# A change to a kernel

A Trainium2 kernel in raw Bass. Each change is traced through the code before it is run; then its result is given, and at the end why.

## The inputs

From the reference program:

~~~python
D_MODEL = 1024
BATCH = 1
SEQ = 512
DEPTH = 2
N_META = 16
D_MIX = D_MODEL
ATTN_WIDTH = D_MIX // 2
CONV_CH = D_MIX - ATTN_WIDTH
N_ATTN_HEADS = 4
V_HEAD_DIM = ATTN_WIDTH // N_ATTN_HEADS
HEAD_DIM = V_HEAD_DIM // 2
QK_WIDTH = N_ATTN_HEADS * 2 * HEAD_DIM
IN_WIDTH = 2 * QK_WIDTH + ATTN_WIDTH + 2 * CONV_CH
CONV_WIDTH = 31
D_FF = -(-8 * D_MODEL // (3 * 256)) * 256
ROPE_THETA = 10000.0
Q_BLOCK = 128
NORM_EPS = 1e-5
DEPTH_2 = 1
DN_HEADS = 8
DN_HEAD_DIM = 128
DN_W = DN_HEADS * DN_HEAD_DIM
DN_CONV = 4
DN_CHUNK = 64
NSA_HEADS = 16
NSA_GROUPS = 4
NSA_REP = NSA_HEADS // NSA_GROUPS
NSA_HEAD_DIM = 64
NSA_W = NSA_HEADS * NSA_HEAD_DIM
NSA_KV_W = NSA_GROUPS * NSA_HEAD_DIM
CMP_LEN = 32
CMP_STRIDE = 16
CMP_HIDDEN = 2 * NSA_HEAD_DIM
SLC_LEN = 64
SLC_TOPK = 8
WINDOW = 256
ATT_QBLK = 128
SLC_QBLK = 64
D_FF_2 = 4 * D_MODEL
IN_WIDTH_2 = 4 * DN_W + 2 * DN_HEADS + NSA_W + 6 * NSA_KV_W + 3 * NSA_HEADS + 2 * D_MODEL
EPS = 1e-6
NEG = -1e30
FORCE = 1e9
def setup_inputs(seed=0):
    out = dict(first_inputs(seed))
    for name, value in second_inputs(seed + 1).items():
        if name != "x":
            out[name + "_2"] = value
    return out
def setup_inputs(seed=0):
    import zlib
    import numpy as np
    out = dict(_drawn_inputs(seed))
    spreads = {}
    factors = {'b_glu': 3.426,
     'conv_ln_g': 3.503,
     'conv_ln_b': 3.98,
     'lam_q1': 3.204,
     'subln_g': 3.186,
     'norm_mix_2': 4.225,
     'dn_out_norm_2': 8.0,
     'nsa_q_norm_2': 26.397,
     'nsa_k_norm_cmp_2': 64.0,
     'nsa_k_norm_slc_2': 41.985,
     'nsa_k_norm_win_2': 43.698,
     'cmp_pos_k_2': 8.0,
     'cmp_pos_v_2': 28.416,
     'norm_mlp_2': 12.164,
     'norm2_g': 2.799}
    for name, (base, spread) in spreads.items():
        noise = np.random.default_rng([zlib.crc32(name.encode()), seed]).standard_normal(out[name].shape)
        drawn = base * np.exp(spread * noise) if base else spread * noise
        out[name] = __import__('jax').numpy.asarray(drawn.astype(out[name].dtype))
    for name, factor in factors.items():
        out[name] = (out[name] * factor).astype(out[name].dtype)
    return out
~~~

## The kernel

This version passes the check below. Parts that the changes do not touch are left out, as marked.

~~~python
import math
from contextlib import ExitStack
import numpy as np
import concourse.bass as bass
from concourse import mybir
F32 = mybir.dt.float32
F32R = mybir.dt.float32r
ALU = mybir.AluOpType
ACT = mybir.ActivationFunctionType
AX = mybir.AxisListType
ds = bass.ds
P = 128
D = 1024
KD = D // P
# ... lines 15 to 21 left out
DEPTH = 2
# ... lines 23 to 42 left out
def first_constants():
# ... lines 44 to 52 left out
    return {
# ... lines 54 to 59 left out
        "eps6": np.full((P, 1), 1e-6, np.float32),
# ... lines 61 to 82 left out
HG = 4
# ... lines 84 to 123 left out
def hybrid_blocks(nc, A, table1, table2, out):
# ... lines 125 to 127 left out
    with ExitStack() as ctx:
# ... lines 129 to 139 left out
        ident, rot, cos, sin, causal, eps5, eps6, lam_init, lam_rest = (
            const1[:, a:a + n] for a, n in tab1.values())
        ones = keep("ones", [P, 2])
# ... lines 143 to 152 left out
        rms = keep("rms", [P, 32])
        rstd = keep("rstd", [P, 32])
# ... lines 155 to 171 left out
        x_tok = put("x_tok", [P, 4, D], work)
        meta_tok = put("meta_tok", [N_META, D], work + 16 * D)
        rows_vec = put("rows_vec", [111, P], work + 20 * D)
        rows_conv = put("rows_conv", [TAPS * 4, DEPTH, P], work + 20 * D + 512)
        rows_dn = put("rows_dn", [P, P], work + 20 * D + 1536)
        rows_first = put("rows_first", [KD, P], work + 20 * D + 2048)
        first_sq = put("first_sq", [P, KD, T1], work + 20 * D + 3072)
# ... lines 179 to 243 left out
        mlp_sum = put("mlp_sum", [P, SEQ], tmp + 8192)
# ... lines 245 to 301 left out
        y_tok = put("y_tok", [P, NT2, D], tmp)
        x2_dram = nc.dram_tensor("x2_dram", (P, KD, SEQ), F32, kind="Internal").ap()
        gate_dram = nc.dram_tensor("gate_dram", (2 * KD, P, SEQ), F32, kind="Internal").ap()
        ps = ctx.enter_context(nc.psum_tensor("ps", [P, 8, 512], F32))
# ... lines 306 to 321 left out
        sq_ready = sem("sq_ready")
        sq_dve = sem("sq_dve")
        sums_done = sem("sums_done")
        rms_ready = sem("rms_ready")
        rstd_ready = sem("rstd_ready")
        rows_ready = sem("rows_ready")
# ... lines 328 to 463 left out
        Q0, M0, X0 = DEPTH * 26, 2 * DEPTH, DEPTH
# ... lines 465 to 497 left out
        def wide(x, shape, axis):
            return x.unsqueeze(axis).to_broadcast(shape)
# ... lines 500 to 538 left out
        VEC = {"norm1": 0, "norm2": 8, "a_bias": 16, "gate_bias": 20, "conv_b": 24, "ln_g": 28,
# ... lines 540 to 542 left out
        def _(sp):
# ... lines 544 to 548 left out
            sp.dma_start(x_tok[:, :, 512:D], x_rows[:, :, 512:D]).then_inc(setup_in, 16)
# ... lines 550 to 649 left out
        def _(pe):
# ... lines 651 to 655 left out
            def row_sums(idx):
                pe.wait_ge(sq_dve, idx + 1)
                for a, w in ((0, 512), (512, LAST)):
                    last = nc.tensor.matmul(ln_rows_at[:, a:a + w], ones[:, 0:1].to_broadcast([P, P]),
                                            square_sum[:, a:a + w], start=True, stop=True)
                last.then_inc(sums_done, 1)
            def spread(col, at, rows):
                for t in range(NT1):
                    p0, n = tok_tile(t)
                    last = nc.tensor.matmul(rows[:, p0:p0 + n], col[:, at + t:at + t + 1].to_broadcast([P, P]),
# ... lines 666 to 686 left out
            for pair in range(2):
                for l in range(DEPTH):
                    q, k = (vec_cols[0:64, LAM + 4 * pair + 2 * i + l:LAM + 4 * pair + 2 * i + l + 1] for i in range(2))
                    last = nc.tensor.matmul(ps[:, 7, P + 2 * pair + l:P + 2 * pair + l + 1], q.to_broadcast([64, P]), k,
                                            start=True, stop=True)
            last.then_inc(lam_step, 1)
            for l in range(DEPTH):
                first = l * PANELS_L
                def glu_pair(n, glu_at, hn_at, p=0, idx=None, adds=None, parts=HALVES):
                    for s in range(2):
# ... lines 697 to 710 left out
                        for j, oc, a, w, count in parts:
# ... lines 712 to 715 left out
                            if idx is not None and s and j >= 2:
                                pe.wait_ge(rms_ready, idx + 1)
# ... lines 718 to 724 left out
                def value_columns():
                    pe.wait_ge(gate_scaled, l * GLUS + 8)
                    pe.wait_ge(rstd_ready, l * 2 + 1)
                    for t in range(NT1):
                        p0, n = tok_tile(t)
                        last = nc.tensor.matmul(ps[0:n, 3, t:t + 1], rstd_rows[0:1, p0:p0 + n], ones[0:1, 0:1],
# ... lines 731 to 778 left out
                def conv_mean_rows():
                    pe.wait_ge(conv_done, l * 3 + 3)
                    pe.wait_ge(taps_added, l * GROUPS1 + GROUPS1)
                    for c in range(4):
                        for a, w in ((0, 512), (512, LAST)):
                            last = nc.tensor.matmul(ln_rows_at[:, a:a + w], ones[:, 0:1].to_broadcast([P, P]),
# ... lines 785 to 787 left out
                def conv_square_rows():
                    pe.wait_ge(ln_sq, l + 1)
                    pe.wait_ge(rope_done, l * KD + KD)
                    for a, w in ((0, 512), (512, LAST)):
                        last = nc.tensor.matmul(ln_rows_at[:, a:a + w], ones[:, 0:1].to_broadcast([P, P]),
# ... lines 793 to 893 left out
                def head_sums1(hd):
                    pe.wait_ge(sub_sq, l * 4 + (hd + 1))
                    for t in range(NT1):
                        c = NT1 * hd + t
                        last = nc.tensor.matmul(ps[:, 4, c:c + 1], sq[:, hd % 2, P * t:P * t + P], ones[:, 0:1],
                                                start=False, stop=True, skip_group_check=True)
                    last.then_inc(sub_stat, 1)
                def head_rows1(hd):
# ... lines 902 to 905 left out
                    spread(rstd, NT1 * hd, line[:, 1024 * (hd % 2):1024 * (hd % 2) + T1]).then_inc(sub_rows, 1)
# ... lines 907 to 959 left out
            def norm_sums(x, at):
                for t in range(NT2):
                    last = nc.tensor.matmul(ps[:, 6, at + t:at + t + 1], x[:, tile(t)], ones[:, 0:1], start=True, stop=True)
                return last
            def spread2(col, at, bank):
                for t in range(NT2):
                    last = nc.tensor.matmul(ps[:, bank, tile(t)], col[:, at + t:at + t + 1].to_broadcast([P, P]), ident,
                                            start=True, stop=True)
                return last
            def column_sums(c, at, bank=6):
                for t in range(NT2):
                    last = nc.tensor.matmul(ps[:, bank, at + t:at + t + 1], sq[:, c % 2, tile(t)], ones[:, 0:1],
# ... lines 972 to 977 left out
            pe.wait_ge(sq_dve, M0 + 1)
            norm_sums(square_sum[:, N_META:T1], 0)
            norm_sums(gained_sum[:, N_META:T1], NT2).then_inc(sums_done, 1)
            pe.wait_ge(rms_ready, M0 + 1)
            spread2(rstd, 12, 4).then_inc(rows_ready, 1)
            spread2(rstd, 8, 5).then_inc(rows_ready, 1)
            pe.wait_ge(w_split, N0 + 3)
            pe.wait_ge(ws_ready, 1)
            for k in range(KD):
                pe.wait_ge(hn_ready, (M0 + 1) * KD + k + 1)
# ... lines 988 to 1008 left out
            for c in range(24):
# ... lines 1010 to 1019 left out
                if c == 6:
# ... lines 1021 to 1024 left out
                    nc.tensor.matmul(ps[:, 6, 2 * NC:4 * NC], ones[:, 0:1].to_broadcast([P, P]), g_half.rearrange(flat),
# ... lines 1026 to 1190 left out
            def key_rows_of(m):
                if m >= 2:
                    pe.wait_ge(n_scaled, m - 1)
                for t in range(NT2):
                    for i in range(2):
                        c = 2 * (NT2 * m + t) + i
                        last = nc.tensor.matmul(ps[HD * i:HD * (i + 1), 4 + m % 2, tile(t)],
                                                n_rstd[:, c:c + 1].to_broadcast([P, HD]), ident, start=True, stop=True)
# ... lines 1199 to 1237 left out
            nc.tensor.matmul(ps[:, 5, 0:P], n_rstd[:, 96:97].to_broadcast([P, P]), ident, start=True, stop=True
# ... lines 1239 to 1337 left out
                    last = nc.tensor.matmul(out_sums()[:, tile(a)], vc[:, g, tile(a)], pc_t, start=False, stop=True,
                                            skip_group_check=True)
                last.then_inc(pv2_done, 1)
            def gate_fill(f, chunks):
                pn = PN_GATE + f // 2
                if chunks[0] == 0:
                    if f % 2 == 0:
                        pe.wait_ge(w_split, N0 + pn + 3)
                    if f:
                        pe.wait_ge(gate_copied, f)
                    else:
                        pe.wait_ge(nsa_copied, 24)
                for k in chunks:
                    last = product(ps[:, 7, :], pn % 2, k, f % 2, hx(hn_hi, k, 0, SEQ), hx(hn_lo, k, 0, SEQ),
                                   k == 0, k == KD - 1)
                if chunks[-1] == KD - 1:
                    last.then_inc(products_done, 1)
            value_fill(16)
            head_sums(11)
            pe.wait_ge(nsa_copied, 16)
            pe.wait_ge(n_scaled, 4)
            selected_scores(0)
            value_fill(17)
            value_fill(18)
            window_scores(0)
            for f in range(19, 24):
                value_fill(f)
            pe.wait_ge(nsa_copied, 24)
            for u in range(UNITS):
                if u + 1 < UNITS:
                    selected_scores(u + 1)
                selected_out(u)
                gate_fill(u, range(1, 2))
                window_out(u)
                gate_fill(u, range(4, KD))
            def first_mixed(chunks):
                for k in chunks:
                    pe.wait_ge(o_ready, k + 1)
                    for n in range(2):
                        last = product(ps[:, n, :], PN_MDN % 2, k, n, odn_hi[:, k, :], odn_lo[:, k, :], k == 0, k == KD - 1)
                        if k == KD - 1:
                            last.then_inc(products_done, 1)
            pe.wait_ge(w_split, N0 + PN_MDN + 3)
            first_mixed(range(KD))
            pe.wait_ge(gate_copied, UNITS)
            pe.wait_ge(o_taken, UNITS)
            pe.wait_ge(p_t_ready, len(turn_no))
            for m, (pn, hi, lo) in enumerate(((PN_MDN, odn_hi, odn_lo), (PN_MNS, nq_hi, nq_lo))):
                for c in range(0 if m else 2, KD):
                    if c % 2 == 0:
                        pe.wait_ge(w_split, N0 + pn + c // 2 + 3)
                    if c == 0:
                        pe.wait_ge(o_ready, KD * m + KD)
                    if m:
                        pe.wait_ge(merged_part, c + 1)
                    fill(c, (pn + c // 2) % 2, c % 2, hi.rearrange(flat), lo.rearrange(flat))
            pe.wait_ge(merged_part, 16)
            for f in range(KD):
                if f % 2 == 0:
                    pe.wait_ge(w_split, N0 + PN_WO + f // 2 + 3)
                for k in range(KD):
                    if f == 0:
                        pe.wait_ge(merged_ready, k + 1)
                    last = product(ps[:, f, :], f // 2 % 2, k, f % 2, hx(hn_hi, k, 0, SEQ), hx(hn_lo, k, 0, SEQ),
# ... lines 1402 to 1410 stand in the diff
                for f in range(2):
                    last = product(ps[:, f, :], 0, k, f, hx(hn_hi, k, 0, SEQ), hx(hn_lo, k, 0, SEQ), k == 0, k == KD - 1)
                    if k == KD - 1:
                        last.then_inc(products_done, 1)
            pe.wait_ge(w_split, N0 + PN_UP[0] + 4)
            for f in range(2, 4):
                pe.wait_ge(relu_sq_ready, f + 1)
                fill(f, 1, f % 2, hn_hi, hn_lo)
            for part in range(2):
                with pe.Fori(1 - part, 4) as i:
                    for f in range(4):
                        if f % 2 == 0:
                            pe.wait_ge(w_split, i * 2 + (N0 + PN_UP[part] + f // 2 + 3))
                        if part:
                            pe.wait_ge(x2_added, KD + f + 1)
                        pe.wait_ge(relu_sq_ready, i * 4 + (16 * part + f + 1))
                        fill(f, f // 2, f % 2, hn_hi, hn_lo)
                def down(slot, kf, c, kk, first=False):
                    w0 = D * kk + P * c
                    x_hi = f_hi[:, kf, :].rearrange(flat)
                    x_lo = f_lo[:, kf, :].rearrange(flat)
                    for j, (w, x) in enumerate(((whi, x_hi), (whi, x_lo), (wlo, x_hi))):
                        last = nc.tensor.matmul(ps[:, c, :], w[:, slot, w0:w0 + P], x,
                                                start=(first and j == 0), stop=False, skip_group_check=True)
                    return last
                if part:
                    pe.wait_ge(x2_added, 2 * KD)
                first_panel = N0 + PN_DN[part]
                pe.wait_ge(f_ready, 16 * part + 4 + 2)
                pe.wait_ge(w_split, first_panel + 3)
                for kk in range(2):
                    for c in (4, 5, 6, 7, 0, 1, 2, 3):
                        if kk == 0 and c < 4:
                            pe.wait_ge(relu_sq_ready, 16 * part + 16 + c + 1)
                        last = down(0, slice(kk, kk + 1), c, kk, kk == 0)
                last.then_inc(products_done, 1)
                pe.wait_ge(w_split, first_panel + 4)
                for kk in range(2):
                    for c in range(KD):
                        last = down(1, slice(2 + kk, 3 + kk), c, kk)
                last.then_inc(products_done, 1)
                pe.wait_ge(f_ready, 16 * part + 16 + 2)
                with pe.Fori(1, 3) as i:
                    for s in range(2):
                        pe.wait_ge(w_split, i * 2 + (first_panel + s + 3))
                        for kk in range(2):
                            for c in range(KD):
                                last = down(s, ds(i * 4 + (2 * s + kk), 1), c, kk)
                        last.then_inc(products_done, 1)
                pe.wait_ge(w_split, first_panel + 6 + 3)
                for kk in range(2):
                    for c in range(KD):
                        last = down(0, slice(12 + kk, 13 + kk), c, kk)
                last.then_inc(products_done, 1)
                def turned_back(c):
                    pe.wait_ge(x2_added, 2 * KD + c + 1)
                    for t in range(NT2):
                        last = nc.tensor.transpose(ps[:, c, tile(t)], x2[:, c, tile(t)], ident)
                    last.then_inc(y_turned, 1)
                pe.wait_ge(w_split, first_panel + 7 + 3)
                for c in range(KD):
                    for kk in range(2):
                        last = down(1, slice(14 + kk, 15 + kk), c, kk)
                    last.then_inc(products_done, 1)
# ... lines 1475 to 1479 left out
        def _(act):
# ... lines 1481 to 1513 left out
            def norm(idx):
                nc.scalar.preload_act_table_set("natural_log_exp_and_others")
                act.wait_ge(sums_done, idx + 1)
                nc.scalar.activation(rstd_rows, ln_rows_at, ACT.Ln, bias=eps5, scale=1.0 / D).then_inc(rms_ready, 1)
                act.drain()
                nc.scalar.activation(rstd_rows, rstd_rows, ACT.Exp, scale=-0.5).then_inc(rstd_ready, 1)
            upper(0, 0, None)
            for c in range(KD):
# ... lines 1522 to 1525 left out
                if c == 5:
                    act.wait_ge(lam_step, 1)
                    nc.scalar.activation(lam_exp, ps[:, 7, P:P + 2 * DEPTH], ACT.Exp).then_inc(lam_step, 1)
# ... lines 1529 to 1540 left out
            for l in range(DEPTH):
# ... lines 1542 to 1544 left out
                nc.scalar.preload_act_table(ACT.Sigmoid)
                def tap_products(j):
# ... lines 1547 to 1553 left out
                    for m in range(GROUP):
                        tap = EARLY + GROUP * i + m
                        last = nc.scalar.activation(tap_prod[:, m, :], z[:, 0, tap:tap + T1], ACT.Copy,
                                                    scale=lay_conv[:, 4 * tap:4 * tap + 1])
                    last.then_inc(taps_ready, 1)
                for p in range(2):
                    for j in range(4):
                        act.wait_ge(gate_scaled, l * GLUS + (4 * p + j + 1))
                        nc.scalar.activation(glu_gate[:, j, :], glu_gate[:, j, :], ACT.Sigmoid,
                                             bias=lay[:, VEC["gate_bias"] + 2 * p + j // 2:][:, 0:1]
                                             ).then_inc(gate_act, 1)
                    upper(use0 + (p + 1), 0, ev + (EV_GLU + 8 * p + 4))
                    if p == 1:
                        act.wait_ge(v_cols, l * 2 + 1)
                        nc.scalar.copy(rstd[:, 0:4], ps[:, 3, 0:4])
                        nc.scalar.copy(rstd[0:LAST, 4:5], ps[0:LAST, 3, 4:5])
# ... lines 1570 to 1573 left out
                for j in range(2):
                    for t in range(NT1):
                        n = tok_tile(t)[1]
                        act.wait_ge(products_done, ev + (EV_V + f + 1))
                        nc.scalar.activation(v_tok[0:n, t, PW * j:PW * (j + 1)], ps[0:n, qkv_bank(f), 0:PW], ACT.Copy,
                                             scale=rstd[0:n, t:t + 1]).then_inc(qkv_copied, 1)
# ... lines 1580 to 1582 left out
                for j in range(4):
                    for oc in range(2):
                        for half in range(2):
                            act.wait_ge(products_done, ev + (EV_V + f + 1))
                            nc.scalar.activation(qk_raw[:, 4 * (j % 2) + 2 * (j // 2) + oc, HALF * half:HALF * (half + 1)],
                                                 ps[:, qkv_bank(f), 0:HALF], ACT.Copy, scale=1.0 if j % 2 else 0.125
# ... lines 1589 to 1592 left out
                def exponentials(u):
# ... lines 1594 to 1600 left out
                    for c in range(2):
                        top = neg_top[:, u % 2, c:c + 1]
                        if u == TAIL:
                            nc.scalar.activation(probs4[:, 0, c, 0:512], s[:, c, :], ACT.Exp, bias=top,
                                                 accum_out=tail_mass[:, 0, c:c + 1])
                            last = nc.scalar.activation(probs4[:, 0, c, 512:T1], ps[:, 6, LAST * c:LAST * (c + 1)], ACT.Exp,
                                                        bias=top, accum_out=tail_mass[:, 1, c:c + 1])
                        else:
                            at = NT1 * hd + t
                            last = nc.scalar.activation(probs4[:, u % 2, c, 0:P * (t + 1)], s[:, c, :], ACT.Exp, bias=top,
# ... lines 1611 to 1633 left out
                nc.scalar.preload_act_table_set("natural_log_exp_and_others")
                exponentials(0)
                for u in range(UNITS1):
# ... lines 1637 to 1641 left out
                    if u == 0:
                        act.wait_ge(ln_mean_rows, l + 1)
                        nc.scalar.activation(mean_sb, ln_rows_at, ACT.Copy, scale=1.0 / 512).then_inc(ln_mean_copied, 1)
                    if u == 6:
                        act.wait_ge(ln_stat, l + 1)
                        nc.scalar.activation(ln_rows_at, ln_rows_at, ACT.Ln, bias=eps5, scale=1.0 / 512)
                        act.drain()
                        nc.scalar.activation(ln_rows_at, ln_rows_at, ACT.Exp, scale=-0.5).then_inc(ln_rms, 1)
                    if u == 8:
                        for c in range(4):
                            act.wait_ge(ln_t, l * 4 + (c + 1))
                            nc.scalar.activation(conv[:, c * T1:(c + 1) * T1], conv[:, c * T1:(c + 1) * T1], ACT.Silu,
                                                 bias=lay[:, VEC["ln_b"] + c:][:, 0:1],
                                                 scale=lay[:, VEC["ln_g"] + c:][:, 0:1]).then_inc(ln_silu, 1)
# ... lines 1656 to 1663 left out
                nc.scalar.preload_act_table(ACT.Sqrt)
                act.wait_ge(sub_stat, l * 4 + 4)
                nc.scalar.activation(rms[:, 0:4 * NT1], ps[:, 4, 0:4 * NT1], ACT.Sqrt, scale=1.0 / P).then_inc(sub_rms, 1)
# ... lines 1667 to 1674 left out
                nc.scalar.preload_act_table(ACT.Silu)
# ... lines 1676 to 1715 left out
            nc.scalar.preload_act_table(ACT.Sqrt)
            act.wait_ge(rstd_ready, M0 + 1)
            nc.scalar.activation(rstd[:, 8:16], rstd[:, 0:8], ACT.Sqrt).then_inc(rms_ready, 1)
            split2((M0 + 1) * KD)
            def small_steps(c):
# ... lines 1721 to 1728 left out
                if c == 3:
                    nc.scalar.preload_act_table_set("natural_log_exp_and_others")
                    nc.scalar.activation(a_exp[:, 0, :], head_rows[:, 0, :], ACT.Exp)
                    act.wait_ge(a_abs_ready, 1)
                    nc.scalar.activation(a_ln.rearrange(flat), a_abs.rearrange(flat), ACT.Exp, scale=-1.0)
                    act.drain()
                    nc.scalar.activation(a_ln.rearrange(flat), a_ln.rearrange(flat), ACT.Ln, bias=ones[:, 0:1]
# ... lines 1736 to 1742 left out
            def token_rows(c):
# ... lines 1744 to 1746 left out
                if c >= 16:
                    for t in range(NT2):
                        last = nc.scalar.activation(v_tok2[:, t, hh, :], rows[:, t, :], ACT.Copy,
                                                    scale=beta[:, t, hh:hh + 1])
# ... lines 1751 to 1757 left out
            for c in range(24):
# ... lines 1759 to 1771 left out
                if c == 18:
                    nc.scalar.activation(key_ln.rearrange(flat), sq_k.rearrange(flat), ACT.Ln, bias=eps6
                                         ).then_inc(key_ln_ready, 1)
                if c == 20:
                    nc.scalar.preload_act_table_set("natural_log_exp_and_others")
                    act.wait_ge(cols1_ready, 1)
                    nc.scalar.activation(w_col.rearrange(flat), g_w.rearrange(flat), ACT.Exp)
                    nc.scalar.activation(ke_col.rearrange(flat), g_e.rearrange(flat), ACT.Exp)
                    nc.scalar.activation(row_b.rearrange(flat), key_ln.rearrange(flat), ACT.Exp, scale=-0.5)
                    for ch in range(2):
                        nc.scalar.activation(q_col.rearrange(flat)[half_rows(1 - ch), :],
                                             g_cum.rearrange(flat)[half_rows(ch), :], ACT.Exp)
                    nc.scalar.activation(g_last.rearrange("p c t h -> p (c t h)"), ps[:, 6, 2 * NC:4 * NC], ACT.Exp)
                    act.drain().then_inc(col_exps, 1)
            swish(23)
            def decay_exp(t):
                act.wait_ge(dec_ready, t + 1)
                nc.scalar.activation(decay, decay, ACT.Exp).then_inc(dexp_done, 1)
            nc.scalar.preload_act_table_set("natural_log_exp_and_others")
# ... lines 1791 to 1801 left out
            def values_out(k, t, ch, g):
# ... lines 1803 to 1807 left out
                for j in range(HG):
                    last = nc.scalar.activation(o_scaled[r, k % 2, j, :], ps[other, piece_bank(k), tile(j)], ACT.Copy,
                                                scale=q_col[other, t, HG * g + j:HG * g + j + 1])
# ... lines 1811 to 1820 left out
            def out_roots(n, t0, t1):
                nc.scalar.preload_act_table(ACT.Sqrt)
                act.wait_ge(o_var, n)
                nc.scalar.activation(o_inv[:, t0:t1, :], o_inv[:, t0:t1, :], ACT.Sqrt).then_inc(o_rms, 1)
# ... lines 1825 to 1845 left out
            nc.scalar.preload_act_table(ACT.Silu)
# ... lines 1847 to 1867 left out
            def gelu(n):
# ... lines 1869 to 1871 left out
                nc.scalar.activation(c_gelu[:, 0:GROUPS * N_CMP], ps[:, 7, 0:GROUPS * N_CMP], ACT.Gelu_apprx_tanh,
                                     bias=pos_sum)
                act.drain().then_inc(gelu_ready, 1)
            def head_rms(a, b):
                nc.scalar.activation(n_rms[:, a:b], ps[:, 6, a:b], ACT.Sqrt, bias=eps6, scale=1.0 / HD)
            def exponentials(u, part):
                slot, (_, t) = u % 2, units[u]
                act.wait_ge(tops_ready, 3 * u + part + 1)
                if part == 2:
                    p = p_cmp[slot][:, :, 0:N_CMP]
                    nc.scalar.activation(p, p, ACT.Exp)
                else:
                    i, p, w = ((B_SLC, p_slc[slot], P * (t + 1)), (B_WIN, p_win[slot], P * min(t + 1, 3)))[part]
                    for r in range(REP):
                        nc.scalar.activation(p[:, r, 0:w], p[:, r, 0:w], ACT.Exp, bias=s_neg[:, slot, i, r:r + 1],
                                             scale=head_col(q_rstd, u, r), accum_out=s_mass[:, slot, i, r:r + 1])
# ... lines 1888 to 1930 left out
                if f == 19:
                    exponentials(0, 0)
                if f == 21:
                    exponentials(0, 1)
                    exponentials(0, 2)
            def turned_copy(key, dst, src):
                j = turn_no[key]
                act.wait_ge(p_turned, j + 1)
                if j >= 2:
                    act.wait_ge(pv2_done, j - 1)
                nc.scalar.copy(dst, src(4 + j % 2)).then_inc(p_t_ready, 1)
            def block_copies(u, kind, n):
                for b in range(n):
                    turned_copy((kind, u, b), p_t[:, turn_no[kind, u, b] % 2, :], lambda bank: ps[:, bank, :])
            def out_copy(u):
                g, t = units[u]
                act.wait_ge(pv2_done, turn_no["cmp", u, 0] + 1)
                nc.scalar.copy(nq[:, 2 * g:2 * g + 2, tile(t)], out_sums().rearrange("p (a n) -> p a n", a=2)
                               ).then_inc(o_taken, 1)
            def dn_upper(chunks):
                act.wait_ge(win_scored, REP * UNITS)
                for c in chunks:
                    nc.scalar.copy(odn_hi[:, c, :], qkv[:, 16 + c, :]).then_inc(o_hi_ready, 1)
            for u in range(UNITS):
                t = units[u][1]
                block_copies(u, "slc", t + 1)
                if u + 1 < UNITS:
                    exponentials(u + 1, 0)
                if u == UNITS - 1:
                    dn_upper(range(0, 4))
                block_copies(u, "win", min(t + 1, 3))
                turned_copy(("cmp", u, 0), pc_t, lambda bank: ps[:, bank, 0:P])
                if u + 1 < UNITS:
                    exponentials(u + 1, 1)
                    out_copy(u)
                    exponentials(u + 1, 2)
                else:
                    out_copy(u)
                    dn_upper(range(4, KD))
                if u % 2 == 0 and u:
                    follow(PN_GATE + u // 2 - 1, EV_GATE + u)
            def split_out(dst, src):
                for c in range(KD):
                    nc.scalar.copy(dst[:, c, :], src(c)).then_inc(o_hi_ready, 1)
            follow(PN_GATE + 7, EV_GATE + UNITS)
            act.drain()
            split_out(nq_hi, lambda c: nq[:, c, :])
            act.wait_ge(gates_moved[0], 16 * (UNITS // 2 + 1))
            for c in range(KD):
                nc.scalar.activation(merged[:, c, :], merged[:, c, :], ACT.Sigmoid).then_inc(sig_ready, 1)
                if c % 4 == 3:
                    follow(PN_MDN + c // 4, EV_MDN + c // 2 + 1)
            act.wait_ge(gates_moved[1], 16 * (UNITS // 2 + 1))
            for c in range(KD):
                nc.scalar.activation(sig2[:, c, :], sig2[:, c, :], ACT.Sigmoid).then_inc(sig_ready, 1)
                if c % 4 == 3:
                    follow(PN_MDN + 2 + c // 4, EV_MDN + 4 + c // 2 + 1)
            for c in range(KD):
                act.wait_ge(merged_part, KD + c + 1)
                nc.scalar.copy(hx(hn_hi, c, 0, SEQ), merged[:, c, :]).then_inc(merged_hi, 1)
                if c % 2:
                    follow(PN_MNS + c // 2, EV_MNS + c + 1)
            for f in range(KD):
                act.wait_ge(x2_added, f + 1)
# ... lines 1995 to 2003 stand in the diff
                    for f in range(4):
                        e = i * 4 + (E0 + EV_UP[part] + f + 1)
                        act.wait_ge(products_done, e)
                        act.wait_ge(relu_sq_ready, i * 4 + (16 * part + f + 3))
                        nc.scalar.activation(relu[:, f % 2, :], ps[:, f, :], ACT.Relu).then_inc(relu_ready, 1)
                        if f % 2:
                            upper(i + (N0 + PN_UP[part] + 2) // 2, f // 2, e)
                if part == 0:
                    with act.Fori(0, 3) as i:
                        for s in range(2):
                            upper(i + (N0 + PN_DN[0] + 2) // 2, s, i * 2 + (E0 + EV_DN[0] + s + 1))
                    for s in range(2):
                        upper(3 + (N0 + PN_DN[0] + 2) // 2, s, E0 + EV_DN[0] + (7, 15)[s])
                else:
                    with act.Fori(0, 3) as i:
                        for s in range(2):
                            upper(i + (N0 + PN_DN[1] + 2) // 2, s, i * 2 + (E0 + EV_DN[1] + s + 1))
            for c in range(KD):
                act.wait_ge(y_turned, c + 1)
                nc.scalar.copy(y_tok[:, :, P * c:P * (c + 1)], ps[:, c, :].rearrange("p (t n) -> p t n", t=NT2)
                               ).then_inc(y_copied, 1)
        @block.vector
        def _(dve):
            def gain(at, c, gains, used=True):
                if c >= 4 or used:
                    dve.wait_ge(hn_ready, at + (c - 3))
                nc.vector.tensor_scalar(gained[:, c % 4, :], h[:, c, :], gains(c), None, ALU.mult).then_inc(t_ready, 1)
            def add_square(at, c, acc, squares=lambda c: sq[:, c % 2, 0:T1], again=False):
                if c:
                    dve.drain()
                dve.wait_ge(sq_ready, at + (c + 1))
                x = squares(c)
                if c == 0:
                    nc.vector.tensor_copy(acc, x)
                    if again:
                        nc.vector.tensor_copy(gained_sum, gained_sq[:, 0, :])
                else:
                    if again:
                        nc.vector.tensor_tensor(gained_sum, gained_sum, gained_sq[:, c % 2, :], ALU.add)
                    last = nc.vector.tensor_tensor(square_sum if c == KD - 1 else acc, acc, x, ALU.add)
                    if c == KD - 1:
                        last.then_inc(sq_dve, 1)
            def by_rows(out, x, half):
                return nc.vector.tensor_tensor(out, x, rstd_rows[:, HALF * half:HALF * (half + 1)], ALU.mult)
            nc.vector.memset(ones, 1.0)
            nc.vector.memset(sq, 0.0)
            nc.vector.memset(diff, 0.0)
            nc.vector.memset(q_tail, 0.0)
            nc.vector.memset(mass, 1.0)
            for x in (hn_hi, hn_lo):
                nc.vector.memset(x[:, KD * T1:].bitcast(F32), 0.0)
            dve.wait_ge(x_turned, 1)
            nc.vector.tensor_copy(h[:, :, 0:N_META],
                                  ps[:, 6, 0:N_META * KD].rearrange("p (c n) -> p c n", c=KD))
            nc.vector.tensor_copy(vec_cols[:, 0:KD], ps[:, 6, 504:512])
            dve.drain().then_inc(h_copied, 1)
            for c in range(4):
                dve.wait_ge(x_turned, c + 2)
                x, g = ps[:, 4 + c % 2, :], vec_cols[:, c:c + 1]
                nc.vector.tensor_scalar(gained[:, c, 0:N_META], h[:, c, 0:N_META], g, None, ALU.mult)
                nc.vector.tensor_scalar(gained[:, c, N_META:T1], x, g, None, ALU.mult)
                nc.vector.tensor_copy(h[:, c, N_META:T1], x).then_inc(h_copied, 1)
                dve.drain().then_inc(t_ready, 1)
            for c in range(4, KD):
# ... lines 2068 to 2086 left out
            for l in range(DEPTH):
# ... lines 2088 to 2119 left out
                def scaled_gate(p, j):
                    dve.wait_ge(rstd_ready, l * 2 + 1)
# ... lines 2122 to 2188 left out
                def difference(u):
# ... lines 2190 to 2193 left out
                    if u == TAIL:
                        nc.vector.tensor_tensor(weight, tail_mass[:, 0, :], tail_mass[:, 1, :], ALU.add)
                        dve.drain()
                        nc.vector.reciprocal(ratio, weight)
# ... lines 2198 to 2206 left out
                    nc.vector.reciprocal(weight[:, slot:slot + 1], mass[:, 1, at:at + 1])
# ... lines 2208 to 2247 left out
                nc.vector.reciprocal(rstd[:, 0:4 * NT1], rms[:, 0:4 * NT1]).then_inc(sub_rstd, 1)
# ... lines 2249 to 2269 left out
                for part, n in enumerate(FC):
                    with dve.Fori(0, n // 2) as i:
                        e = ev + EV_FF[part] + i * 8
                        for j, oc, a, w, count in ff_parts(l):
                            dve.wait_ge(rstd_ready, l * 2 + 2)
# ... lines 2275 to 2314 left out
            dve.wait_ge(sums_done, M0 + 1)
            nc.vector.tensor_scalar(rms[:, 0:4], ps[:, 6, 0:4], 1.0 / D, 1e-5, ALU.mult, ALU.add)
            dve.drain()
            nc.vector.reciprocal(rstd[:, 0:4], rms[:, 0:4])
            dve.drain()
            nc.vector.scalar_tensor_tensor(rms[:, 4:8], ps[:, 6, 4:8], 1.0 / D, rstd[:, 0:4], ALU.mult, ALU.mult)
            dve.drain()
            nc.vector.tensor_scalar(rms[:, 8:12], rms[:, 4:8], 1e-6, None, ALU.add)
            dve.drain()
            nc.vector.reciprocal(rms[:, 12:16], rms[:, 8:12])
            dve.drain()
            nc.vector.tensor_tensor(rstd[:, 4:8], rstd[:, 0:4], rms[:, 12:16], ALU.mult).then_inc(rstd_ready, 1)
            dve.wait_ge(hn_ready, (M0 + 1) * KD)
            dve.wait_ge(rows_ready, 1)
            for c in range(KD):
                scaled2((M0 + 1) * KD, c, h[:, c, N_META:T1], mix_cols[:, c:c + 1], ps[:, 4, :])
                if c == 1:
                    dve.wait_ge(rows_ready, 2)
# ... lines 2333 to 2358 left out
            dve.wait_ge(hn_ready, (M0 + 2) * KD)
# ... lines 2360 to 2447 left out
            def out_normed(n, t0, t1):
                dve.wait_ge(o_rms, n)
                nc.vector.reciprocal(o_inv[:, t0:t1, :], o_inv[:, t0:t1, :])
# ... lines 2451 to 2496 left out
            nc.vector.reciprocal(n_rstd[:, 96:97], n_rms[:, 96:97]).then_inc(n_rstd_ready, 1)
            nc.vector.reciprocal(n_rstd[:, 0:32], n_rms[:, 0:32]).then_inc(n_rstd_ready, 1)
# ... lines 2499 to 2511 left out
            nc.vector.reciprocal(n_rstd[:, 32:96], n_rms[:, 32:96])
# ... lines 2513 to 2553 left out
                nc.vector.tensor_reduce(s_neg[:, slot, B_CMP, :], cmp[:, :, 0:N_CMP], AX.X, ALU.max, negate=True)
                dve.drain()
                nc.vector.tensor_tensor(cmp[:, :, 0:N_CMP], cmp[:, :, 0:N_CMP], wide(s_neg[:, slot, B_CMP, :], [P, REP, N_CMP], 2),
                                        ALU.add).then_inc(tops_ready, 1)
            def weigh(u, branch):
                slot, (g, t) = u % 2, units[u]
                step = {B_SLC: 1, B_WIN: 2, B_CMP: 3}[branch]
                factor, mass_of = s_weight[:, branch, :], s_mass[:, slot, branch, :]
                dve.wait_ge(exps_done, 3 * u + step)
                if branch == B_CMP:
                    nc.vector.reduce_sum(mass_of, p_cmp[slot][:, :, 0:N_CMP], AX.X)
                    dve.drain()
                nc.vector.reciprocal(factor, mass_of)
                dve.drain()
                own = gates[:, t, 3 * REP * g:3 * REP * (g + 1)].rearrange("p (r i) -> p i r", i=3)
                nc.vector.tensor_tensor(factor, factor, own[:, branch, :], ALU.mult)
                dve.drain()
                if branch == B_CMP:
                    if t == 0:
                        nc.vector.tensor_scalar(factor, factor, valid[:, 0:1], None, ALU.mult)
                        dve.drain()
                    p = p_cmp[slot][:, :, 0:N_CMP]
                    nc.vector.tensor_tensor(p, p, wide(factor, [P, REP, N_CMP], 2), ALU.mult).then_inc(p_weighed, 1)
                    return
                p, w = (p_slc[slot], P * (t + 1)) if branch == B_SLC else (p_win[slot], P * min(t + 1, 3))
                for r in range(REP):
                    last = nc.vector.tensor_scalar(p[:, r, 0:w], p[:, r, 0:w], s_weight[:, branch, r:r + 1], None, ALU.mult)
                last.then_inc(p_weighed, 1)
            def gate_copy(f):
                dve.wait_ge(products_done, E0 + EV_GATE + f + 1)
                if f >= 2:
                    dve.wait_ge(gates_moved[f % 2], 16 * (f // 2))
                nc.vector.tensor_copy(gate_out[:, f % 2, :], ps[:, 7, :]).then_inc(gate_copied, 1)
            selected_in(0)
            window_in(0)
            weigh(0, B_SLC)
            for u in range(UNITS):
                weigh(u, B_WIN)
                weigh(u, B_CMP)
                if u:
                    gate_copy(u - 1)
                if u + 1 < UNITS:
                    selected_in(u + 1)
                    window_in(u + 1)
                    weigh(u + 1, B_SLC)
            gate_copy(UNITS - 1)
            for c in range(KD):
                dve.wait_ge(products_done, E0 + EV_MDN + c + 1)
                dve.wait_ge(sig_ready, c + 1)
                nc.vector.tensor_tensor(merged[:, c, :], merged[:, c, :], ps[:, c, :], ALU.mult).then_inc(merged_part, 1)
            for c in range(KD):
                dve.wait_ge(products_done, E0 + EV_MNS + c + 1)
                dve.wait_ge(sig_ready, KD + c + 1)
                nc.vector.tensor_tensor(sig2[:, c, :], sig2[:, c, :], ps[:, c, :], ALU.mult)
                dve.drain()
                nc.vector.tensor_tensor(merged[:, c, :], merged[:, c, :], sig2[:, c, :], ALU.add).then_inc(merged_part, 1)
            dve.wait_ge(x2_moved, 32)
            def mlp_square(c):
                acc = ps[:, 0, :]
                dve.wait_ge(sq_ready, (M0 + 1) * KD + c + 1)
                if c == 0:
                    nc.vector.tensor_copy(acc, sq[:, 0, 0:SEQ])
                elif c < KD - 1:
                    nc.vector.tensor_tensor(acc, acc, sq[:, c % 2, 0:SEQ], ALU.add)
# ... lines 2618 to 2634 stand in the diff
            nc.vector.memset(slope4, 0.0).then_inc(relu_sq_ready, 4)
            for part in range(2):
                with dve.Fori(0, 4) as i:
                    for f in range(4):
                        dve.wait_ge(relu_ready, i * 4 + (16 * part + f + 1))
                        dve.wait_ge(f_ready, i * 4 + (16 * part + f + 1))
                        if part:
                            dve.wait_ge(products_done, E0 + EV_DN[0] + 15)
                        u = relu_sq[:, f % 2, :]
                        nc.vector.scalar_tensor_tensor(u, ps[:, f, :], 0.0, relu[:, f % 2, :], ALU.max, ALU.mult
                                                       ).then_inc(relu_sq_ready, 1)
                        dve.drain()
                        nc.vector.tensor_copy(f_hi[:, ds(i * 4 + f, 1), :].rearrange(flat), u).then_inc(f_hi_ready, 1)
                for c in range(KD):
                    dve.wait_ge(products_done, E0 + EV_DN[part] + 7 + c + 1)
                    nc.vector.tensor_tensor(x2[:, c, :], x2[:, c, :], ps[:, c, :], ALU.add).then_inc(x2_added, 1)
                dve.drain()
        @block.gpsimd
        def _(pool):
            def lower(n, slot):
                pool.wait_ge(w_hi, n + 1)
                for half in range(2):
                    part = slice(PANEL // 2 * half, PANEL // 2 * (half + 1))
                    last = nc.gpsimd.tensor_tensor(wlo[:, slot, part], wraw[:, slot, part],
                                                   whi[:, slot, part].bitcast(F32), ALU.subtract)
                last.then_inc(w_split, 1)
            def chunk_rest(at, c):
                pool.wait_ge(hi_ready, at + (c + 1))
                nc.gpsimd.tensor_tensor(hn(hn_lo, c, 0, T1), gained[:, c % 4, :], hn(hn_hi, c, 0, T1).bitcast(F32),
                                        ALU.subtract).then_inc(hn_ready, 1)
            nc.gpsimd.memset(tail_top, 0.0).then_inc(w_split, 2)
            nc.gpsimd.memset(neg_top, 0.0).then_inc(ff_ready, 4)
            lower(0, 0)
            for c in range(KD):
                chunk_rest(0, c)
            lower(1, 1)
            for l in range(DEPTH):
                first = l * PANELS_L
                acc = conv[:, 0:T1]
                def rope_products(m):
                    pool.wait_ge(qkv_copied, l * 26 + rot_from[m])
                    if m >= 2:
                        pool.wait_ge(rope_done, l * KD + (m - 1))
                    nc.gpsimd.tensor_tensor(rope_a[:, m % 2, :], qk_raw[:, rot_chunks[m], :], cos_r, ALU.mult
                                            ).then_inc(rope_a_ready, 1)
                for j in range(10):
                    if j == 6:
                        pool.wait_ge(rstd_ready, l * 2 + 1)
                        pool.wait_ge(glu_used, l * GLUS + 8)
                        for dst, src in ((cos_r, cos), (sin_r, sin)):
                            nc.gpsimd.tensor_tensor(dst, src, rstd_rows, ALU.mult)
                        pool.drain()
                    if j == 9:
                        for m in range(2, 6):
                            rope_products(m)
                    lower(first + (j + 2), j % 2)
                    if j == 2:
                        pool.wait_ge(glu_used, l * GLUS + 5)
                    if 2 <= j < 2 + GROUPS1:
                        pool.wait_ge(taps_ready, l * GROUPS1 + (j - 1))
                        for i in range(GROUP):
                            last = nc.gpsimd.tensor_tensor(acc, acc, tap_prod[:, i, :], ALU.add)
                            if i < GROUP - 1:
                                pool.drain()
# ... lines 2699 to 2770 left out
            pool.wait_ge(sums_done, M0 + 1)
            pool.wait_ge(ws_hi_ready, 1)
            nc.gpsimd.tensor_tensor(ws_lo, w_small.rearrange(flat), ws_hi.bitcast(F32), ALU.subtract).then_inc(ws_ready, 1)
            norm2(M0 + 1)
# ... lines 2775 to 2837 left out
            norm2(M0 + 2)
# ... lines 2839 to 2856 left out
def kernel(**inputs):
# ... lines 2858 to 2865 left out
    out = nc.dram_tensor("out", (1, SEQ, D), F32, kind="ExternalOutput").ap()
# ... lines 2867 to 2869 left out
~~~

## The check

Each version is built for the chip and then run in the instruction-level simulator with its race detector on. The run must end, and the outputs must be finite and agree with the reference within bounds. A version can fail by a data race, a semaphore race, a deadlock, NaN or inf, wrong values, a read of memory that it has not written, or a refusal by the build. The simulator fills memory that was never written with NaN and refuses most reads of bytes that still belong to an earlier tile. The race detector takes semaphore waits and drains, with what follows from them, as order. Queue order serves between TensorE's matmuls and transposes, except in the row-tile case below; on another engine it does not order a compute instruction's write after an earlier compute instruction's read, whatever the distance. It also counts as data races, when nothing orders them, two engines on one PSUM bank and 32-partition quadrant, reads included; two matmuls from different row tiles of one tiling mode into one bank and quadrant; and two Pool instructions in which different Q7 cores both read or both write the same 16 partitions, the cores being counted from each operand's start partition. A wait on an engine's compute instruction covers its earlier compute instructions. Most reads of SBUF or PSUM bytes last written under another tensor's name are refused, padding included.

## Change 1, to the kernel above

~~~diff
--- before.py
+++ after.py
@@ -1402,9 +1402,7 @@
                                    k == 0, k == KD - 1)
                 last.then_inc(products_done, 1)
             pe.wait_ge(sq_dve, M0 + 2)
-            norm_sums(mlp_sum, 0).then_inc(sums_done, 1)
-            pe.wait_ge(rms_ready, M0 + 2)
-            spread2(rstd, 8, 4).then_inc(rows_ready, 1)
+            nc.tensor.matmul(ps[:, 4, :], ones[:, 0:1].to_broadcast([P, P]), mlp_sum, start=True, stop=True).then_inc(sums_done, 1)
             pe.wait_ge(w_split, N0 + PN_UP[0] + 3)
             for k in range(KD):
                 pe.wait_ge(hn_ready, (M0 + 2) * KD + k + 1)
@@ -1995,9 +1993,11 @@
                 nc.scalar.activation(sq[:, f % 2, 0:SEQ], x2[:, f, :], ACT.Square).then_inc(sq_ready, 1)
                 if f % 2:
                     follow(PN_WO + f // 2, EV_WO + f + 1)
-            nc.scalar.preload_act_table(ACT.Sqrt)
-            act.wait_ge(rstd_ready, M0 + 2)
-            nc.scalar.activation(rstd[:, 8:12], rstd[:, 0:4], ACT.Sqrt).then_inc(rms_ready, 1)
+            nc.scalar.preload_act_table_set("natural_log_exp_and_others")
+            act.wait_ge(sums_done, M0 + 2)
+            nc.scalar.activation(ps[:, 4, :], ps[:, 4, :], ACT.Ln, bias=eps6, scale=1.0 / D)
+            act.drain()
+            nc.scalar.activation(ps[:, 4, :], ps[:, 4, :], ACT.Exp, scale=-0.5).then_inc(rows_ready, 1)
             split2((M0 + 2) * KD)
             for part in range(2):
                 with act.Fori(0, 4) as i:
@@ -2618,17 +2618,15 @@
                 else:
                     nc.vector.tensor_tensor(mlp_sum, acc, sq[:, c % 2, 0:SEQ], ALU.add).then_inc(sq_dve, 1)
             for f in range(KD):
+                if f == KD - 1:
+                    mlp_square(f - 1)
                 dve.wait_ge(products_done, E0 + EV_WO + f + 1)
                 nc.vector.tensor_tensor(x2[:, f, :], x2[:, f, :], ps[:, f, :], ALU.add).then_inc(x2_added, 1)
                 dve.drain()
-                if f:
+                if f and f < KD - 1:
                     mlp_square(f - 1)
             dve.drain()
             mlp_square(KD - 1)
-            dve.wait_ge(sums_done, M0 + 2)
-            nc.vector.tensor_scalar(rms[:, 0:4], ps[:, 6, 0:4], 1.0 / D, 1e-6, ALU.mult, ALU.add)
-            dve.drain()
-            nc.vector.reciprocal(rstd[:, 0:4], rms[:, 0:4]).then_inc(rstd_ready, 1)
             dve.wait_ge(rows_ready, 3)
             for c in range(KD):
                 scaled2((M0 + 2) * KD, c, x2[:, c, :], col(NORM_MLP + c), ps[:, 4, :])
~~~

### Trace

1. The diff, hunk by hunk.
 - PE: `norm_sums(mlp_sum, 0)` (bank 6, columns 0 to 3), the wait on `rms_ready` M0+2 and `spread2(rstd, 8, 4)` go. One matmul of `ones` by `mlp_sum` into `ps[:, 4, :]` replaces them and increments `sums_done`.
 - ACT: the Sqrt table, the `rstd_ready` wait and the Sqrt into `rstd[:, 8:12]` go. The ln/exp set, a wait on `sums_done` M0+2, a Ln in place on bank 4, a drain, and an Exp that increments `rows_ready` come in.
 - DVE loop: `mlp_square(f - 1)` for f = 7 moves ahead of that trip's wait, add and drain. For f = 1 to 6 it stays behind the drain.
 - DVE tail: the `sums_done` wait, the `tensor_scalar`, its drain and the `reciprocal` with `rstd_ready` go.

2. The new matmul: are its operands legal? `ones[:, 0:1].to_broadcast([P, P])` is the same stationary operand as in `row_sums`, filled by `nc.vector.memset(ones, 1.0)`. The moving operand `mlp_sum` is [P, SEQ] F32, 512 columns, and the output is 512 fp32 columns, exactly the 2 KiB of one bank. With `start=True, stop=True` it opens and closes its own group, and the result is the column sum repeated on every partition. The value is that of the old path: a sum over the 128 partitions for each token, in broadcast form.

3. Who held bank 4 before it? The WO product f = 4 wrote `ps[:, 4, :]`, and DVE read it in `nc.vector.tensor_tensor(x2[:, f, :], x2[:, f, :], ps[:, f, :], ALU.add)` at f = 4. PE waits for `sq_dve` M0+2, which `mlp_square(7)` increments after every add. A wait on that instruction covers the earlier DVE ones, so bank 4 is free. The same wait covers the writing of `mlp_sum`.

4. ACT on bank 4. The Ln waits for `sums_done` M0+2, which is the new matmul's increment; the previous one, M0+1, comes from the mix norm. A drain stands between Ln and Exp, so the in-place read after write is ordered. `eps6` is [P, 1] of 1e-6, matching the old 1e-6 that was added after the factor 1/D. Exp(-0.5·Ln(mean + 1e-6)) is the reciprocal root. An fp32 ACT write to PSUM is allowed.

5. `rows_ready`: does the count 3 still arrive, and can a foreign increment meet an earlier wait? The mix norm's two `spread2(...).then_inc(rows_ready, 1)` give 1 and 2, and DVE waits for 1 and 2 there. ACT's increment follows `sums_done` M0+2, which follows `sq_dve` M0+2, which DVE gives only after those waits. It can only be the third. `dve.wait_ge(rows_ready, 3)` then precedes the `scaled2` reads of bank 4, and that closes it.

6. Removed waits. The PE wait on `rms_ready` M0+2 guarded `rstd[:, 8:12]`, which is no longer read here. The ACT wait on `rstd_ready` M0+2 and the DVE wait on `sums_done` lose their consumers as well. No printed line waits afterwards for `rms_ready` M0+2 or `rstd_ready` M0+2. Order from DVE to ACT still runs over `sq_dve` and `sums_done`.

7. The moved `mlp_square`. Is there a deadlock at f = 7? `mlp_square(6)` waits for `sq_ready` (M0+1)·KD+7. ACT squares chunk 6 after `act.wait_ge(x2_added, 7)`, which DVE's add at f = 6 gives. Of the products, the ACT `follow` before that, at f = 5, needs product EV_WO+6 only. PE's product f = 7 does not depend on this square. No cycle.

8. Does ACT overwrite `sq` too early? Square f writes slot f % 2 after `x2_added` f+1. At f = 7 it writes slot 1, last read by `mlp_square(5)`, which DVE runs in trip 6, ahead of the add of trip 7. The wait on that add covers it. Slot 0, read by `mlp_square(6)`, gets no chunk after 6 in this loop.

9. What orders the accumulator? It is `acc = ps[:, 0, :]`, read and written by `nc.vector.tensor_tensor(acc, acc, sq[:, c % 2, 0:SEQ], ALU.add)` for c = 1 to 6, after a copy at c = 0. Run by hand:
 - f = 1: wait, add, `x2_added` 2, drain, `mlp_square(0)` writes acc.
 - f = 2: add, drain, `mlp_square(1)`. The drain stands between the write of c = 0 and the read of c = 1.
 - f = 6: add, `x2_added` 7, drain, `mlp_square(5)` reads and writes acc.
 - f = 7: the new `if f == KD - 1` branch runs `mlp_square(6)` at once: `wait_ge(sq_ready, ...+7)`, then a read and write of acc. Only afterwards come the wait on `products_done`, the add and the drain.
 Between the acc write of c = 5 and the acc read of c = 6 there is no drain.

10. Could the semaphore wait stand in for the drain? The `sq_ready` increment of chunk 6 follows `x2_added` 7. That increment sits on the add of trip 6, which is issued before `mlp_square(5)`, and a wait covers only that add and earlier work. `mlp_square(5)` carries no increment: only the c = 7 branch has `.then_inc(sq_dve, 1)`. PE's product f = 7 cannot carry it either, as DVE waits for that product later. The body of `mlp_square` as printed holds no drain.

11. Does queue order on VectorE suffice? The Trainium skill, on VectorE, says that the per-op pipeline flush does not make a same-engine read after write safe, with stale data measured where no semaphore stands between. One intervening DVE op is said to remove it on silicon, but no engine op intervenes here, only a wait. The checker takes just waits and drains as order. The accesses cover the same 2 KiB of bank 0 on all partitions, so this read after write (and the write after write) is unordered.

12. The tail: `mlp_square(6)`, add f = 7, drain, `dve.drain()`, `mlp_square(7)`. The last accumulation is drained, now twice over, while the pair 5 and 6 lost its only one.

13. Weighing. The new bank-4 path, its semaphores and its arithmetic hold up. The one fault is the missing drain between `mlp_square(5)` and `mlp_square(6)` on `ps[:, 0, :]`. It is in program order on one queue and so independent of the schedule. The forecast is a data race, reported before any value could be compared.

Verdict before the run: it fails with a data race (chance of passing: 4 in 100).

### Result

The version failed with a data race.

~~~text
RaceCondition: Single-core race (core 0)
READ(ps) without proper synchronization with prior op WRITE(ps) which is DVE instruction #1967, but this READ is only synchronized with DVE instructions through #1966.
Prior Instruction I-19932 : DVE TensorTensor wait:S[sq_ready]>=46 out=[dt.float32@ps_set:[[4096, 128], [1, 512]]] in=[dt.float32@ps_set:[[4096, 128], [1, 512]], dt.float32@sq_67_set+640:[[1280, 128], [1, 512]]] op=AluOpType.add 
Current Instruction I-19934 : DVE TensorTensor wait:S[sq_ready]>=47 out=[dt.float32@ps_set:[[4096, 128], [1, 512]]] in=[dt.float32@ps_set:[[4096, 128], [1, 512]], dt.float32@sq_67_set:[[1280, 128], [1, 512]]] op=AluOpType.add 
~~~

## Trying a fix

Steps 9 and 10 found this fault. I-19932, DVE #1967 with `sq_ready` >= 46, is `mlp_square(5)`; I-19934 with >= 47 is `mlp_square(6)`, whose read of `ps[:, 0, :]` is ordered only through #1966. The branch `if f == KD - 1:` must supply the drain.

~~~diff
--- before.py
+++ after.py
@@ -2620,4 +2620,5 @@
             for f in range(KD):
                 if f == KD - 1:
+                    dve.drain()
                     mlp_square(f - 1)
                 dve.wait_ge(products_done, E0 + EV_WO + f + 1)
~~~

The new drain completes `mlp_square(5)` before `mlp_square(6)` reads or writes the accumulator; every other pair already has one. It waits for earlier DVE work only, so it changes no count and closes no cycle. The hidden risks are the bank 4 path, with Ln and Exp in place and `rows_ready` raised by ACT, and a left-out line that still waits for `rms_ready` or `rstd_ready` at M0 + 2. The printed order on bank 4 holds, so a pass is likely. Chance of passing: 91 in 100.

The patched version passed the check.

The pass confirms that the patched version's order satisfies the race detector and that the new bank 4 path gives values within bounds; it was not run on a chip. The drain cures the fault and adds no more order than the pair needs. It keeps the move that the change made: `mlp_square(6)` still precedes the wait for product 7. A drain after `mlp_square(f - 1)` in trip 6 would serve too.

## Why change 1 failed

The check takes only semaphore waits and drains, with what follows from them, as order for a read after a write on VectorE. Before the change, trip 7's own `dve.drain()` stood between the two squares.

The Trainium skill, on VectorE, agrees that the per-op pipeline flush does not make a same-engine read after write safe. Harm on a chip is unclear: the stale reads measured there are a per-partition statistic and a tile's tail, not a full 512-column operand in PSUM (not run).

The trace in hindsight. Steps 9, 10 and 11 decided it and hold: the missing drain, the semaphore that does not cover the writer, and queue order that does not serve. Step 7 rests partly on a guess: the body of `follow` is left out, so that it "needs product EV_WO+6 only" is not shown. The pass of the patched version settles in the simulator the doubts of steps 2 to 8: bank 4, the count 3 on `rows_ready`, the removed waits and the reuse of `sq` raise no objection there.

To carry over. When an accumulation step moves to the other side of a loop's drain, list for each neighbouring pair the drain, or the wait on the increment of the writer or of a later compute instruction of its engine, that remains between them; a wait reached through an increment issued before the writer covers nothing of it.
